# A change to a kernel

A Trainium2 kernel in Tile. Each change is traced through the code before it is run; then its result is given, and at the end why.

## The inputs

From the reference program:

~~~python
D_MODEL = 1024
BATCH = 1
SEQ = 512
DEPTH = 1
D_CONV = 512
CONV_K = 3
N_HEADS = 8
HEAD_DIM = 64
D_ATTN = N_HEADS * HEAD_DIM
N_IDX_HEADS = 8
IDX_DIM = 64
TOPK_MAX = 256
Q_BLOCK = 128
N_BUCKETS = 32
MAX_EXACT = 16
MAX_DISTANCE = 128
D_FF = -(-8 * D_MODEL // (3 * 256)) * 256
EPS = 1e-6
PROJ_SIZES = (
    D_CONV, D_CONV, D_CONV,
    D_ATTN, HEAD_DIM, HEAD_DIM,
    N_IDX_HEADS * IDX_DIM, IDX_DIM,
    N_IDX_HEADS,
    D_MODEL, D_MODEL,
)
N_PROJ = int(sum(PROJ_SIZES))
PROJ_SPLITS = [int(v) for v in np.cumsum(PROJ_SIZES)[:-1]]
QK_NOPE_DIM = 64
QK_ROPE_DIM = 32
V_HEAD_DIM = 64
Q_LORA_RANK = 384
KV_LORA_RANK = 256
ROPE_BASE = 10000.0
QK_DIM = QK_NOPE_DIM + QK_ROPE_DIM
ATTN_WIDTH = N_HEADS * V_HEAD_DIM
CONV_CHANNELS = 512
CONV_KERNEL = 31
N_GROUPS = 4
EXPERTS_PER_GROUP = 8
TOP_K_IN_GROUP = 2
D_EXPERT = 128
SPLIT_POINTS = tuple(int(v) for v in np.cumsum([Q_LORA_RANK, KV_LORA_RANK, QK_ROPE_DIM, 2 * CONV_CHANNELS]))
def setup_inputs(seed=0):
    out = dict(first_inputs(seed))
    for name, value in second_inputs(seed + 1).items():
        if name != "x":
            out[name + "_2"] = value
    return out
def setup_inputs(seed=0):
    import zlib
    import numpy as np
    out = dict(_drawn_inputs(seed))
    spreads = {}
    factors = {'b_gate': 8.0,
     'g_ffn': 3.578,
     'ada_b_2': 3.328,
     'norm1_g_2': 8.0,
     'norm2_g_2': 5.184,
     'q_norm_g_2': 8.0,
     'kv_norm_g_2': 8.0,
     'conv_b_2': 8.0,
     'conv_ln_g_2': 8.0,
     'conv_ln_b_2': 8.0,
     'router_group_b_2': 8.0,
     'router_expert_b_2': 7.902,
     'final_norm_g_2': 2.764}
    for name, (base, spread) in spreads.items():
        noise = np.random.default_rng([zlib.crc32(name.encode()), seed]).standard_normal(out[name].shape)
        drawn = base * np.exp(spread * noise) if base else spread * noise
        out[name] = __import__('jax').numpy.asarray(drawn.astype(out[name].dtype))
    for name, factor in factors.items():
        out[name] = (out[name] * factor).astype(out[name].dtype)
    return out
~~~

## The kernel

This version passes the check below. Parts that the changes do not touch are left out, as marked.

~~~python
import math
from contextlib import ExitStack, nullcontext
from itertools import chain
import numpy as np
import concourse.bass as bass
import concourse.tile as tile
from concourse import mybir
F32 = mybir.dt.float32
F32R = mybir.dt.float32r
I32 = mybir.dt.int32
ACT = mybir.ActivationFunctionType
ALU = mybir.AluOpType
AX = mybir.AxisListType
PSUM = bass.MemoryType.PSUM
P = 128
S = 512
D = 1024
NB = 4
# ... lines 19 to 22 left out
NG = 16 + 8
# ... lines 24 to 30 left out
UQ = {}
TAG = 6
GV = 3
LNG = ()
GCN = 12
GLA = (2, 1, 0, 0, 0, 0, 0, 0)
CO = (0, 0, 0, 1, 1, 1, 1, 1)
HIN = 1
PV1 = ()
PV2 = (0, 2)
# ... lines 41 to 47 stand in the diff
KS = 0
NDEF = 5
SE = 0
CB = 48
KAE = 0
RAE = 0
QKE = ()
HP = ()
LC = 1
NH = 7
# ... lines 58 to 64 left out
GB1 = (1, 1, 1, 1, 1, 1, 1, 1, 0, 0)
NGA = 4
SC = (4, 4, 4, 4)
TOP = 3
GA1 = (0, 0, 0, 1, 0, 1, 0, 1, 1, 0)
NW = 9
NCH = 2
LOOP = 16
LF = True
NX = 15
# ... lines 75 to 81 stand in the diff
EXA = (0, 0, 0, 3)
EXP = (3, 0, 0, 3, 3, 3, 5, 6)
BF16 = mybir.dt.bfloat16
def tile_blocks(W, cols, K, mc):
    W = W[:, cols]
    M = W.shape[1] // P
    return np.ascontiguousarray(
        W.reshape(K, P, M // mc, mc, P).transpose(2, 1, 3, 0, 4))
def fcol(v):
    return np.ascontiguousarray(v.reshape(-1, P).T)
def rel_bucket_np(n):
    n = np.maximum(n, 0)
    large = 16 + (np.log(np.maximum(n, 1).astype(np.float32) / np.float32(16))
                  / np.float32(math.log(8)) * np.float32(16)).astype(np.int32)
    return np.where(n < 16, n, np.minimum(large, 31))
# ... lines 97 to 109 left out
def arrays(i):
    a = {}
    cat = np.concatenate
    a["xT"] = np.ascontiguousarray(i["x"][0].T.reshape(DB, P, S).transpose(1, 0, 2))
    W = i["w_in"][0]
    r = np.arange
# ... lines 116 to 118 left out
    a["w_vi"] = np.ascontiguousarray(
        cat([W[:, 2112:2176], W[:, 2752:2760]], 1).reshape(DB, P, 72).transpose(1, 0, 2))
# ... lines 121 to 127 left out
    a["w_ya"] = tile_blocks(i["w_branch_a"][0], r(D), 4, 2)
    a["w_yb"] = tile_blocks(i["w_branch_b"][0], r(D), 4, 2)
    a["w_o1"] = tile_blocks(i["w_out"][0], r(D), DB, 1)
    g, u = i["w_ffn_gate"][0], i["w_ffn_up"][0]
    gu = np.stack([g.reshape(D, FB, P), u.reshape(D, FB, P)], 2).reshape(D, 2 * FB * P)
    a["w_gu"] = tile_blocks(gu, r(2 * FB * P), DB, 1)
    dn = i["w_ffn_down"][0]
    a["w_dn"] = np.stack([tile_blocks(dn[h * 1408:(h + 1) * 1408], r(D), 11, 1) for h in range(2)])
    cw = i["conv_w"][0]
    a["vec1"] = cat([fcol(i["g_mix"][0]), fcol(i["b_gate"][0]),
                     np.ascontiguousarray(cw.T.reshape(4, P, 3).transpose(1, 0, 2)).reshape(P, 12),
                     fcol(i["g_ffn"][0]), fcol(i["g_final"])], 1)
    a["rel"] = np.ascontiguousarray(i["rel_bias"])
# ... lines 141 to 157 left out
    a["w_uv"] = np.ascontiguousarray(
        kv[:, cat([r(128 * h + 64, 128 * h + 128) for h in range(8)])].reshape(2, P, 512).transpose(1, 0, 2))
    a["w_oa"] = tile_blocks(i["w_o_attn_2"][0], r(D), 4, 2)
    a["w_co"] = tile_blocks(i["w_conv_out_2"][0], r(D), 4, 2)
    a["w_o2"] = tile_blocks(i["w_out_2"][0], r(D), DB, 1)
    a["ada"] = np.ascontiguousarray(i["ada_w_2"][0].reshape(DB, P, 6, D).transpose(2, 0, 1, 3))
    a["wr"] = np.ascontiguousarray(
        cat([i["router_group_w_2"][0], i["router_expert_w_2"][0]], 1).reshape(DB, P, 36).transpose(1, 0, 2))
    a["br"] = np.ascontiguousarray(cat([i["router_group_b_2"][0], i["router_expert_b_2"][0]]).reshape(1, 36))
    eg = i["expert_w_gate_2"][0].reshape(32, DB, P, P)
    eu = i["expert_w_up_2"][0].reshape(32, DB, P, P)
    ed = i["expert_w_down_2"][0].reshape(32, P, D)
    a["we"] = cat([cat([eg, eu], 3).transpose(0, 2, 1, 3).reshape(32, P, 2 * D), ed], 2)
    pos = i["positions_2"].reshape(1, S)
    a["pos"] = np.ascontiguousarray(pos)
    a["posc"] = np.ascontiguousarray(pos.reshape(NB, P).T)
    cw = i["conv_w_2"][0]
    a["vec2"] = cat([fcol(i["norm1_g_2"][0]), fcol(i["norm2_g_2"][0]), fcol(i["q_norm_g_2"][0]),
                     fcol(i["kv_norm_g_2"][0]),
                     np.ascontiguousarray(cw.T.reshape(4, P, 31).transpose(1, 0, 2)).reshape(P, 124),
                     fcol(i["conv_b_2"][0]), fcol(i["conv_ln_g_2"][0]), fcol(i["conv_ln_b_2"][0]),
                     fcol(i["c_2"][0]), fcol(i["ada_b_2"][0]), fcol(i["final_norm_g_2"])], 1)
    cst = np.zeros((P, 896), np.float32)
    cst[:, :128] = np.eye(P)
    cst[:, 128:256] = 1.0 / D
# ... lines 183 to 189 stand in the diff
    mc[:, 40:72] = 2048.0 - 64.0 - mc[:, 8:40]
# ... lines 191 to 199 stand in the diff
    rc[64:, 0] = np.tile(inv, 4)
    rc[64:96, 1] = 0.25
    rc[64:96, 2] = np.float32(math.pi / 2)
    rc[64:, 3] = 1.0
    rc[96:112, 3] = -1.0
    a["rc"] = rc
    oh = np.zeros((32, 640), np.float32)
    d = 511 - r(640)
    oh[rel_bucket_np(d), r(640)] = 1.0
    a["oh"] = oh
    return a
def build(tc, A, out, taps=None):
    nc = tc.nc
    ctx = ExitStack()
    E = ctx.enter_context
    kpool = E(tc.tile_pool(name="kp", bufs=1))
    dram = E(tc.tile_pool(name="dr", bufs=1, space=bass.MemoryType.DRAM))
    xpool = E(tc.tile_pool(name="x", bufs=1, reuse_waits="tile"))
    wpool = E(tc.tile_pool(name="w", bufs=1))
    psp = E(tc.tile_pool(name="ps", bufs=1, space=PSUM))
    lpool_cm = tc.tile_pool(name="l", bufs=1, side="right")
    lpool = lpool_cm.__enter__()
    epool_cm = tc.tile_pool(name="e", bufs=1)
    epool = epool_cm.__enter__()
    V, G = nc.vector, nc.gpsimd
    TT, STT, TS = V.tensor_tensor, V.scalar_tensor_tensor, V.tensor_scalar
    act = nc.scalar.activation
    mm = nc.tensor.matmul
    keep = tc.keep_in_program_order
# ... lines 229 to 233 left out
    EARLY = {"xg", "q", "sc", "mk", "cv", "e", "p", "mA", "hid", "rt", "yc", "lat", "qn", "kn", "kp", "k", "u", "qa", "ka", "q2", "cm", "vv", "ad", "ho"}
    late = []
    def blk(name, dt=F32):
        if late:
            return late[0].tile([P, S], dt, tag="t", bufs=3, name=name)
        pool, tag = (lpool, "b") if name in LATE else (epool, "c") if name in EARLY else (epool, "d") if name in MID else (lpool, "t")
        return pool.tile([P, S], dt, tag=tag, bufs=BUFS[tag], name=name)
    def psum(tag, name=None):
        return psp.tile([P, S], F32, tag=tag, bufs={"mm": 3, "lg": 2, "tp": 2, "po": 1}[tag],
                        name="p" + (name or tag))
    def raw_tile(name="raw", dt=F32):
        return wpool.tile([P, D], dt, tag="w", bufs=NW, name=name)
    def f(t):
        return t.bitcast(F32)
    def const(name, shape, dt=F32, src=None):
        t = kpool.tile(list(shape), dt, name=name)
        nc.sync.dma_start(t, A[name] if src is None else src)
        return t
    vec = const("vec1", (P, NV1))
    cst = kpool.tile([P, 384], F32, name="cst")
    ident, ones = cst[:, 0:128], cst[:, 128:256]
    one1 = kpool.tile([P, P], F32, name="one1")
    G.memset(one1, 1.0)
# ... lines 257 to 262 left out
    def split(v, hi, lo, scale=None, eng=None):
        if scale is None:
            act(hi, v, ACT.Copy)
            (eng or V).tensor_tensor(lo, v, f(hi), ALU.subtract)
        else:
            act(hi, v, ACT.Copy, scale=scale)
            STT(lo, v, scale, f(hi), ALU.mult, ALU.subtract)
    def pair_of(name):
        return blk(name, F32R), blk(name, F32R)
    def spill(t):
        d = dram.tile([P, S], F32, name="spill%d" % len(spills))
# ... lines 274 to 285 left out
    def wsplit(raw, n, eng=None):
        wh, wl = raw_tile("wh", F32R), raw_tile("wl", F32R)
        act(wh[:, :n], raw[:, :n], ACT.Copy)
        (eng or G).tensor_tensor(wl[:, :n], raw[:, :n], f(wh[:, :n]), ALU.subtract)
# ... lines 290 to 298 left out
    def dense(name, K, xs, evac, src=None, m0=0, lead=0, eng=None, raws=None,
              loaded=None):
        src = A[name] if src is None else src
        C, _, mc = src.shape[:3]
        c0 = lead // mc
        if lead:
            ws, pss = [], []
            for c in range(c0):
                raw = raws[c] if raws else wload(src[c].rearrange("p m k c -> p (m k c)"), mc * K * P)
                if loaded:
                    loaded(c, raw)
                w = wsplit(raw, mc * K * P, eng)
                for j in range(mc):
# ... lines 312 to 324 left out
        for c in range(c0, C):
            w = src[c].rearrange("p m k c -> p (m k c)")
            if K <= DB:
                raw = wload(w, mc * K * P)
                if loaded:
                    loaded(c, raw)
                wh, wl = wsplit(raw, mc * K * P)
                for j in range(mc):
                    ps = psum("mm", name)
                    mm3(ps, wh, wl, j * K * P, K, xs)
                    evac(m0 + c * mc + j, ps)
# ... lines 336 to 361 left out
    def four(name="r4"):
        return kpool.tile([P, NB], F32, tag="r4", bufs=12, name=name)
    def spread(r4, out=None):
        dg = blk("s")
        ps = psum("tp", "spread")
        for b in range(NB):
            o = slice(b * P, (b + 1) * P)
            TS(dg[:, o], ident, r4[:, b:b + 1], None, ALU.mult)
            mm(ps[:, o], one1, dg[:, o])
        out = blk("s") if out is None else out
        act(out, ps, ACT.Copy)
        return out
    def rstd_of(ms, scale=1.0, out=None):
        a = four()
        TS(a, ms[:, :NB], scale, EPS, ALU.mult, ALU.add)
        return spread(rsqrt4(a, four), out)
    class Ssq:
        def __init__(self, eng=None):
            self.acc, self.eng = None, eng or V
        def add(self, t, scale=1.0, pin=False):
            sq = blk("sq" if self.acc else "acc")
            i = act(sq, t, ACT.Square, scale=scale)
            if pin:
                keep(i)
            if self.acc is None:
                self.acc = sq
            else:
                self.eng.tensor_tensor(self.acc, self.acc, sq, ALU.add)
        def done(self, t=None):
            ps = psum("tp", "ssq")
            t = self.acc if t is None else t
            for b in range(NB):
                mm(ps[:, b:b + 1], t[:, b * P:(b + 1) * P], ones[:, 0:1])
            return ps
    def x_tile(name):
        return xpool.tile([P, D], F32, tag="x", bufs=4, name=name)
    x = []
    for k in range(DB // 2):
        t = x_tile("x")
        x += [t[:, :S], t[:, S:]]
    first = []
    for k in range(DB):
        nc.sync.dma_start(x[k], A["xT"][:, k])
        if k in (0, 2, 4):
            first.append(wload(A["w_qk"][k // 2].rearrange("p m k c -> p (m k c)"), D))
# ... lines 407 to 410 left out
    xg = []
    ik, kk, iqs, qs = [], [], [], []
    g = dense("w_qk", DB, xg, lambda m, ps: ev_qk(m, ps), src=A["w_qk"][0:NDEF], lead=3, eng=V, raws=first)
    next(g)
    ssq = Ssq(V if SE else G)
    for k in range(DB):
        a = pair_of("xg")
        split(x[k], *a, scale=vcol("g_mix", k))
        xg.append(a)
        ssq.add(x[k], pin=k < KS)
# ... lines 421 to 424 left out
    def norm_h():
        for k in range(DB):
            t = blk("t")
            STT(t, x[k], vcol("g_mix", k), r, ALU.mult, ALU.mult)
            a = pair_of("h")
            split(t, *a, eng=G if k % 2 else V)
            h.append(a)
    def ev_qk(m, ps):
# ... lines 433 to 436 left out
        if m in (0, 5):
# ... lines 438 to 440 left out
            split(ps, *a, scale=s)
            return
        for j in range(2):
            d, p = blk("q", F32R), ps[64 * j:64 * j + 64]
            (iqs if m < 5 else qs).append(d)
            act(d[0:64], p, ACT.Copy)
# ... lines 447 to 456 left out
    act(vi[:72], ps[:72], ACT.Copy)
# ... lines 458 to 461 left out
    iw = kpool.tile([P, NB, 8], F32, name="iw")
    pv = ps[:, :288].rearrange("p (b c) -> p b c", b=NB)
    act(vi_, pv[:, :, 0:64], ACT.Copy)
    TS(iw, pv[:, :, 64:72], float(8 ** -0.5 * 64 ** -0.5), None, ALU.mult)
    sc, mk = {}, {}
    def score(b, i):
# ... lines 468 to 477 left out
        STT(acc, rl[:, :W], iw[:, b, i:i + 1], cmask[:, S - W:] if i == 0 else acc, ALU.mult, ALU.add)
    def topk(b, j):
        W = (b + 1) * P
        acc = sc[b][:, :W]
        m8 = kpool.tile([P, 8], F32, name="m8", tag="m8", bufs=2)
        keep(V.max(m8, acc))
        keep(V.match_replace(acc, m8, acc, -3e38))
        if j == 15:
            mk[b] = blk("mk")[:, :W]
            TS(mk[b], acc, -2e38, -NEG, ALU.is_gt, ALU.mult)
# ... lines 488 to 500 left out
    TS(mk[0], cmask[:, 384:], -1.0, None, ALU.mult)
    oh, bs = raw_tile("oh")[:32, :640], raw_tile("bs")[:8, :640]
    nc.sync.dma_start(oh, A["oh"])
    rel = const("rel", (32, 8))
    bd = dram.tile([8, 640], F32, name="bd")
    for o, n in ((0, 512), (512, 128)):
        ps = psum("tp")
        mm(ps[:8, :n], rel, oh[:, o:o + n])
        TS(bs[:, o:o + n], ps[:8, :n], -1.0, None, ALU.mult)
    nc.sync.dma_start(bd, bs)
    bt = dram.tile([8, P, S], F32, name="bt")
    nc.sync.dma_start(bt, bass.AP(tensor=bd.tensor, offset=bd.offset + 127,
                                    ap=[[640, 8], [-1, P], [1, S]]))
    vec2 = const("vec2", (P, NV2))
    rc = const("rc", (P, 4))
# ... lines 516 to 527 stand in the diff
        j, w = divmod(m, 3)
        if w == 0:
            cs["c"] = blk("t")
            act(cs["c"], ps, ACT.Copy)
        elif w == 1:
            u = blk("u")
            TT(u, ps, cs["c"], ALU.mult)
            y = blk("t")
            cw = V1["conv_w"] + 3 * j
            act(y, u, ACT.Copy, scale=vec[:, cw + 2:cw + 3])
            for s in (1, 2):
                STT(y[:, s:], u[:, :S - s], vec[:, cw + 2 - s:cw + 3 - s], y[:, s:], ALU.mult, ALU.add)
# ... lines 540 to 583 left out
    def ada(g, k):
        if k == 0:
            ad[:] = [blk("ad"), blk("ad")]
        if k < DB:
            raw = wload(A["ada"][g, k], D)
            for q, t in enumerate(ad):
                o = slice(q * S, (q + 1) * S)
                if k == 0:
                    TS(t, raw[:, o], cact[:, :1], None, ALU.mult)
                else:
                    STT(t, raw[:, o], cact[:, k:k + 1], t, ALU.mult, ALU.add)
# ... lines 595 to 599 left out
        act(rs[:64], ps[:64], ACT.Copy)
        for q in range(2):
            nc.sync.dma_start(adad[g:g + 1, q * S:(q + 1) * S], rs[32 * q:32 * q + 1])
        rt = blk("t")
        nc.sync.dma_start(rt[:8, :P], adad[g].rearrange("(a b) -> a b", b=P))
        pt = psum("lg", "adat")
        nc.tensor.transpose(pt[:, :8], rt[:8, :P], ident[:8, :8])
        TT(adac[:, 8 * g:8 * g + 8], pt[:, :8], vcol2("ada_b", 8 * g, 8), ALU.add)
    adad = dram.tile([6, D], F32, name="adad")
    adas = Tasks(*[(ada, g, k) for g in range(6) for k in range(DB + 1)])
    mx, sm, ri = (kpool.tile([P, 8, NB], F32, name=n) for n in ("mx", "sm", "ri"))
    ex, pos_ = {}, {}
    def softmax(h_, b):
        e, r = ex[h_][b], ri[:, h_, b:b + 1]
        act(e, e, ACT.Exp, scale=-1.0, bias=mx[:, h_, b:b + 1], accum_out=sm[:, h_, b:b + 1])
        V.reciprocal(r, sm[:, h_, b:b + 1])
        (G if b in NP else V).tensor_scalar(e, e, r, None, ALU.mult)
    NP = ()
    def head_out(j, po, hi, lo, c=0):
        a, b = slice(64 * j, 64 * j + 64), slice(64 - 64 * j, 128 - 64 * j)
        t = blk(HON)
        act(t[a, c:], po[b, c:], ACT.Copy)
        TT(t[a, c:], po[a, c:], t[a, c:], ALU.add)
        if c:
            act(t[a, :c], po[a, :c], ACT.Copy)
        act(hi[a], t[a], ACT.Copy)
        HO.tensor_tensor(lo[a], t[a], f(hi[a]), ALU.subtract)
    HO = G if HO1 else V
    def copy(v, a, b):
        if v:
            V.tensor_copy(a, b)
        else:
            act(a, b, ACT.Copy)
    strips = {}
    def logits1(h_, b):
        if b == 0:
            for i in range(h_ if h_ else 0, min(h_ + STA, 8)):
                if i not in strips:
                    strips[i] = blk("st")
# ... lines 639 to 647 left out
        G.tensor_tensor(e, strips[h_][:, S - W:], mk[b], ALU.add)
        V.tensor_tensor_reduce(e, ps[:, :W], e, 1.0, 3e38, ALU.add, ALU.min, mx[:, h_, b:b + 1])
    ahl = []
    def values1(h_, s):
# ... lines 652 to 656 left out
        pt = psum("tp")
        for b in range(s, NB):
            nc.tensor.transpose(pt[:, b * P:(b + 1) * P], e[b][:, s * P:(s + 1) * P], ident)
        pts[s] = blk("p")
        o = s * P
        copy(s in PV1, pts[s][:, o:], pt[:, o:])
# ... lines 663 to 669 left out
        if s == NB - 1:
            head_out(j, po, *ahl[h_ // 2], P)
            ex.pop(h_)
# ... lines 673 to 692 left out
    def ev_yb(m, ps):
        t = gate(8 + m)
        TT(t, ps, t, ALU.mult)
        G.tensor_tensor(t, t, mA[m], ALU.add)
# ... lines 697 to 702 left out
    def ev_o(m, ps):
        TT(x[m], ps, x[m], ALU.add)
        ssq.add(x[m])
        a = pair_of("xg")
        split(x[m], *a, scale=vcol("g_ffn", m))
# ... lines 708 to 713 left out
    def rope_tables():
        rt = blk("rt")
        ang, kk, q = blk("t"), blk("t"), slice(64, P)
        posb = blk("posb", I32)
        nc.sync.dma_start(posb, A["pos"].broadcast_to([P, S]))
        V.tensor_copy(rt[q], posb[q])
        TS(ang[q], rt[q], rc[q, 0:1], None, ALU.mult)
        TS(kk[q], ang[q], 1 / (2 * math.pi), rc[q, 1:2], ALU.mult, ALU.add)
        TS(kk[q], kk[q], MAG, MAG, ALU.add, ALU.subtract)
        for cc in (C1, C2, C3):
            STT(ang[q], kk[q], -cc, ang[q], ALU.mult, ALU.add)
        TS(ang[q], ang[q], rc[q, 2:3], 3.1415925, ALU.add, ALU.min)
        TS(ang[q], ang[q], -3.1415925, None, ALU.max)
        act(rt[q], ang[q], ACT.Sin)
        TS(rt[q], rt[q], rc[q, 3:4], None, ALU.mult)
        return rt
    def masks():
        posb = blk("posb", I32)
        nc.sync.dma_start(posb, A["pos"].broadcast_to([P, S]))
        def parts(src, n):
            o = []
            for s, op in ((12, ALU.arith_shift_right), (4095, ALU.bitwise_and)):
                t = blk("t", I32)[:, :n]
                TS(t, src, s, None, op)
# ... lines 738 to 741 left out
        kh_, kl_ = parts(posb, S)
        qh_, ql_ = parts(posc, NB)
        o = []
        for b in range(NB):
            d = blk("t")
            TS(d, kh_, qh_[:, b:b + 1], 4096.0, ALU.subtract, ALU.mult)
            STT(d, kl_, ql_[:, b:b + 1], d, ALU.subtract, ALU.add)
            if b % 2 == 0:
                m = blk("mk").bitcast(BF16)
            o.append(m[:, b % 2 * S:(b % 2 + 1) * S])
            TS(o[b], d, 0.0, -NEG, ALU.is_gt, ALU.mult)
        return o
    gs1 = kpool.tile([P, 8], F32, name="gs1")
    xg = []
    s1, s2 = Ssq(G), Ssq(G)
    r = None
    for half in range(2):
        hid = []
        st = {}
        def ev_gu(m, ps):
            t = blk("t")
            if m % 2 == 0:
                TT(t, ps, r, ALU.mult)
                act(t, t, ACT.Silu)
                G.tensor_tensor(t, t, r, ALU.mult)
                st["g"] = t
            else:
                TT(t, ps, st["g"], ALU.mult)
                a = pair_of("h" if len(hid) < NH else "h1" if len(hid) < NH1 else "hid")
                split(t, *a)
                hid.append(a)
        if half == 0:
            with soon(1):
                r = rstd_of(ssq.done(), out=blk("m2"))
        if half == 0:
            keep(act(cact, vcol2("c", 0, 8), ACT.Silu))
# ... lines 778 to 784 stand in the diff
        def ev_d(m, ps):
            TT(x[m], ps, x[m], ALU.add)
            if half:
                a = pair_of("xg")
                split(x[m], *a, scale=gs1[:, m:m + 1])
                xg.append(a)
                s1.add(x[m])
                s2.add(x[m], scale=vcol("g_final", m))
        if half:
            STT(gs1, adac[:, 8:16], 1.0, vcol2("norm1_g", 0, 8), ALU.add, ALU.mult)
# ... lines 795 to 805 left out
    def rope(ps, d):
# ... lines 807 to 809 left out
        (V if RAE else G).tensor_tensor(d[lo_], d[lo_], b[lo_], ALU.add)
    def ev_lat(m, ps):
        t = blk("lat")
        if m < NL:
            if LC:
                act(t, ps, ACT.Copy)
# ... lines 816 to 818 left out
        else:
            act(t, ps, ACT.Copy)
# ... lines 821 to 825 left out
        if m in (0, 3):
            ssl[m] = Ssq(G)
        ssl[m // 3 * 3].add(lat[m])
    def lat_norm(first, n, g, o, neg):
        with soon(3):
            r = rstd_of(ssl[first].done(), D / (n * P))
        g = vcol2(g, 0, n)
        if neg:
            TS(g, g, -sc_, None, ALU.mult)
        for j in range(n):
            t = lat[first + j]
            STT(t, t, g[:, j:j + 1], r, ALU.mult, ALU.mult)
            o.append(pair_of("qn" if neg else "kn"))
            split(t, *o[j])
    shc = kpool.tile([P, NL], F32, name="shc")
    def shift(c, raw):
        t = blk("t")[:, :P]
        TS(t, raw[:, :P], adac[:, :1], None, ALU.mult)
        for k in range(1, DB):
            STT(t, raw[:, k * P:(k + 1) * P], adac[:, k:k + 1], t, ALU.mult, ALU.add)
        ps = psum("lg", "shift")
        mm(ps[:, :1], t, one1[:, :1])
        act(shc[:, c:c + 1], ps[:, :1], ACT.Copy)
    g = dense("w_lat", DB, xg, ev_lat, src=A["w_lat"][0:NL], lead=3, loaded=shift)
    next(g)
    with soon(0):
        ps1, ps2 = s1.done(), s2.done()
        t = four()
        TS(t, ps1[:, :NB], EPS, EPS * EPS, ALU.mult, ALU.add)
# ... lines 855 to 857 left out
    for k in range(DB):
        t = blk("t")
        STT(t, x[k], gs1[:, k:k + 1], r12, ALU.mult, ALU.mult)
        a, b = pair_of("h")
        act(a, t, ACT.Identity, bias=adac[:, k:k + 1])
        STT(b, t, adac[:, k:k + 1], f(a), ALU.add, ALU.subtract)
# ... lines 864 to 870 left out
    def tap31(y, u, j, k):
        s = 30 - k
        w = vcol2("conv_w", 31 * j + k)
        if s == 0:
            keep(TS(y, u, w, vcol2("conv_b", j), ALU.mult, ALU.add))
        else:
            keep(STT(y[:, s:], u[:, :S - s], w, y[:, s:], ALU.mult, ALU.add))
# ... lines 878 to 887 left out
    def beside(i):
# ... lines 889 to 893 left out
        if i == XD:
            r1 = rstd_of(ps1)
            for k in range(DB):
                STT(x[k], x[k], vcol("g_final", k), r1, ALU.mult, ALU.mult)
    go(dense("w_cv2", DB, h, ev_cv2), beside)
    def values_in():
        wh, wl = wsplit(wload(A["w_uv"].rearrange("p k c -> p (k c)"), 1024), 1024)
        for b in range(NB):
            ps = psum("mm", "v")
            n = 0
            for i, w in ((0, wh), (1, wh), (0, wl)):
                for k in range(2):
                    mm(ps, kn[k][i][:, b * P:(b + 1) * P], w[:, k * S:(k + 1) * S],
# ... lines 907 to 909 left out
            act(vh[b], ps, ACT.Copy)
    vh = []
    qa, ka, ks, qq = [], [], {}, {}
    def ev_q(m, ps):
        t = blk("qa")
        act(t, ps, ACT.Copy)
        rope(t, t)
        qa.append(t)
    def keys():
        wk = wsplit(wload(A["w_uk"][0].rearrange("p m k c -> p (m k c)"), 1024), 1024)
        for i in range(4):
            ps = psum("mm", "k")
            mm3(ps, *wk, i * 2 * P, 2, kn)
            for j in range(2):
                t = blk("ka")
                act(t[:64], ps[64 * j:64 * j + 64], ACT.Copy)
                if KAE:
                    act(t[lo_], kp[0][lo_], ACT.Copy)
                else:
                    G.tensor_copy(t[lo_], kp[0][lo_])
# ... lines 930 to 943 left out
    def values2(h_, s):
# ... lines 945 to 949 left out
        pt = psum("tp")
# ... lines 951 to 1002 left out
    NP, HO = NP2, (G if HO2 else V)
# ... lines 1004 to 1021 left out
    def ev_oa(m, ps):
        g = gate(m)
        TT(g, ps, g, ALU.mult)
        G.tensor_tensor(g, g, mA[m], ALU.add)
        a = mgp.tile([P, S], F32R, tag="mg", bufs=16, name="mg"), mgp.tile([P, S], F32R, tag="mg", bufs=16, name="mg")
# ... lines 1027 to 1029 left out
    mx = E(tc.tile_pool(name="mx", bufs=1, reuse_waits="tile"))
    mgp_cm = tc.tile_pool(name="mg", bufs=1, reuse_waits="tile")
    mgp = mgp_cm.__enter__()
    gs2 = kpool.tile([P, 8], F32, name="gs2")
    STT(gs2, adac[:, 32:40], 1.0, vcol2("norm2_g", 0, 8), ALU.add, ALU.mult)
    pt = psum("lg", "rows")
    nc.tensor.transpose(pt[:8, :P], adac[:, 40:48], ident)
    rt = blk("t")
    act(rt[:8, :P], pt[:8, :P], ACT.Copy)
    rowd = dram.tile([8, P], F32, name="rowd")
    nc.sync.dma_start(rowd, rt[:8, :P])
    def row(c, out):
        for q in range(2):
            dg = blk("s")
            pt = psum("lg", "row")
            for k in range(4):
                o = slice(k * P, (k + 1) * P)
                TS(dg[:, o], ident, c[:, 4 * q + k:4 * q + k + 1], None, ALU.mult)
                mm(pt[:, o], one1, dg[:, o])
            act(out[:, q * S:(q + 1) * S], pt, ACT.Copy)
    pb = psum("lg", "rb")
    for k in range(DB):
        t = blk("t")[:, :P]
        TS(t, one1, adac[:, 24 + k:25 + k], None, ALU.mult)
        mm(pb[:, :36], t, wr[:, k], start=(k == 0), stop=(k == DB - 1))
    rb = kpool.tile([P, 36], F32, name="rb")
    TT(rb, pb[:, :36], br, ALU.add)
    TT(wr, wr, gs2.unsqueeze(2).to_broadcast([P, DB, 36]), ALU.mult)
    ml, mr = [], []
# ... lines 1059 to 1063 left out
    def third():
        i = nt[0] % (NX + NR + NW + NM)
        nt[0] += 1
        if i < NX:
            return mx.tile([P, D], F32, tag="we", bufs=NX, name="we")
        if i < NX + NR:
            return mr[0].tile([P, D], F32, tag="we", bufs=NR, name="we")
        if i < NX + NR + NW:
            return raw_tile("we")
        return ml[0].tile([P, D], F32, tag="we", bufs=NM, name="we")
    def load(src, j, after=False):
        w = third()
        d = keep(nc.sync.dma_start(w, src[:, j * D:(j + 1) * D]))
# ... lines 1077 to 1081 left out
    def more(n, after=False):
# ... lines 1083 to 1089 left out
    mr.append(E(tc.tile_pool(name="mr", bufs=1, side="right", reuse_waits="tile")))
    late.append(mr[0])
    xp_cm = tc.tile_pool(name="xp", bufs=1, reuse_waits="tile")
    xp = xp_cm.__enter__()
    htok = dram.tile([S, D], F32, name="htok")
    acc = dram.tile([S, D], F32, name="acc")
    ssq = Ssq()
    x3t = []
    gt2r = mr[0].tile([P, D], F32, name="gt2r")
    pr = psum("po", "router")
    lgf, pss = [], []
    def ev_o2(m, ps):
        if m == DB - 1:
            lgf.append(x_tile("lgf"))
            act(lgf[0][:36, :S], pr[0:36], ACT.Copy)
        STT(x[m], ps, adac[:, 16 + m:17 + m], x[m], ALU.mult, ALU.add)
        if m == 3:
            nc.sync.dma_start(gt2r, rowd.rearrange("a b -> (a b)").unsqueeze(0).broadcast_to([P, D]))
        if m < DB - 1:
            ssq.add(x[m])
            if m == DB - 2:
                sm1 = four()
                TS(sm1, ssq.done()[:, :NB], EPS, None, ALU.add)
# ... lines 1113 to 1119 left out
        pt = psum("lg", "x3t")
        for b in range(NB):
            nc.tensor.transpose(pt[:, b * P:(b + 1) * P], x[m][:, b * P:(b + 1) * P], ident)
        if m % 2 == 0:
            x3t.append(xp.tile([P, NB, 2 * P], F32, tag="x3t", bufs=2, name="x3t"))
        act(x3t[-1][:, :, m % 2 * P:(m % 2 + 1) * P], pt.rearrange("p (b c) -> p b c", b=NB), ACT.Copy)
        if m % 2:
            for d in (htok, acc):
                nc.sync.dma_start(d.rearrange("(b p) c -> p b c", p=P)[:, :, (m - 1) * P:(m + 1) * P], x3t[-1])
    o2 = dense("w_o2", DB, mg, ev_o2, lead=3, loaded=lambda c, raw: more(EXP[c]))
    next(o2)
    go(o2)
# ... lines 1132 to 1138 stand in the diff
    lgs = lgf[0][:36, S:]
    TT(lgs, pr[64:100], lgf[0][:36, :S], ALU.add)
    pl = psum("tp", "logits")
# ... lines 1142 to 1148 stand in the diff
        if "t" not in of or of["o"] + n > D:
            of["t"], of["o"] = of["new"](), 0
        o = of["o"]
        of["o"] = o + n
        t = of["t"][:, o:o + n]
        if dt != F32:
            t = t.bitcast(dt)
        return t if len(shape) == 1 else t.rearrange(
            "p (a b) -> p a b" if len(shape) == 2 else "p (a b c) -> p a b c" if len(shape) == 3
            else "p (a b c d) -> p a b c d", **dict(zip("abcd"[1:len(shape)], shape[1:])))
    rl = sm_(NB, 36)
    for b in range(NB):
        STT(rl[:, b], pl[:, b * 36:(b + 1) * 36], r4[:, b:b + 1], rb, ALU.mult, ALU.add)
    def bc(t, n):
        return t.unsqueeze(len(t.shape)).to_broadcast(list(t.shape) + [n])
    def first_max(v, n, prio):
        m, oh_, c = sm_(NB), sm_(NB, n), sm_(NB)
        V.tensor_reduce(m, v, AX.X, ALU.max)
        TT(oh_, v, bc(m, n), ALU.is_equal)
        TT(oh_, oh_, prio.unsqueeze(1).to_broadcast([P, NB, n]), ALU.mult)
        V.tensor_reduce(c, oh_, AX.X, ALU.max)
        TT(oh_, oh_, bc(c, n), ALU.is_equal)
        return m, oh_
    gm, og = first_max(rl[:, :, 0:4], 4, moec[:, 4:8])
    ge, gv, d = (kpool.tile([P, *n], F32, name=c) for c, n in (("ge", [NB, 4]), ("gv", [NB]), ("dw", [NB])))
    TT(ge, rl[:, :, 0:4], bc(gm, 4), ALU.subtract)
    act(ge, ge, ACT.Exp)
    ex = sm_(NB, 4, 8)
    TT(ex, rl[:, :, 4:36].rearrange("p b (g e) -> p b g e", g=4), bc(og, 8), ALU.mult)
    es = sm_(NB, 8)
    V.tensor_reduce(es, ex.rearrange("p b g e -> p b e g"), AX.X, ALU.add)
    m1, o1 = first_max(es, 8, moec[:, 0:8])
    e2 = sm_(NB, 8)
    STT(e2, o1, NEG, es, ALU.mult, ALU.add)
    m2_, o2_ = first_max(e2, 8, moec[:, 0:8])
    TT(d, m2_, m1, ALU.subtract)
    act(d, d, ACT.Exp)
    a12, aa = sm_(2, NB, 32), sm_(NB, 32, dt=BF16)
    for j, o in enumerate((o1, o2_)):
        TT(a12[:, j].rearrange("p b (g e) -> p b g e", g=4), bc(og, 8),
# ... lines 1189 to 1195 stand in the diff
    for b in range(NB):
        o = pc[:, b * 32:(b + 1) * 32]
        mm(o, oneb, sh, start=True, stop=False)
        for c in range(b):
            mm(o, oneb, aa[:, c], start=False, stop=False)
        mm(o, trib, aa[:, b], start=False, stop=True)
    nx = kpool.tile([32, P], BF16, name="nx")
    u = sm_(P)[:32]
    keep(TS(u, pc[:32, 128:256], 1.0, 1.0 / 64, ALU.max, ALU.mult))
    TS(u, u, -0.508, MAG, ALU.add, ALU.add)
    TS(nx, u, -MAG, None, ALU.add)
# ... lines 1207 to 1209 left out
    def eb(t):
        return t.unsqueeze(1).to_broadcast([P, NB, 32])
    pf, far, g = sm_(NB, 32), sm_(32), sm_(NB, 32)
    keep(TT(pf, pos, eb(moec[:, 8:40]), ALU.add))
    keep(STT(far, cx[:, :32], 64.0, moec[:, 40:72], ALU.mult, ALU.add))
    keep(STT(g, pos, 63.5, eb(far), ALU.is_gt, ALU.mult))
    keep(TT(pf, pf, g, ALU.add))
    t, sl = sm_(2, NB, 32), sm_(8)
    for j in range(2):
        keep(TT(t[:, j], a12[:, j], pf, ALU.mult))
    keep(V.tensor_reduce(sl.rearrange("p (a b) -> p a b", a=2), t, AX.X, ALU.add))
    sf, sp = sm_(8), sm_(8)
# ... lines 1222 to 1247 stand in the diff
        V.reciprocal(gv, gv)
        w1 = sm_(NB, of=late_)
        TS(w1, d, 1.0, None, ALU.add)
        V.reciprocal(w1, w1)
        TT(rec[:, 0:4, 0], w1, gv, ALU.mult)
        TT(rec[:, 4:8, 0], rec[:, 0:4, 0], d, ALU.mult)
        for j in range(2):
            V.tensor_copy(rec[:, 4 * j:4 * j + 4, 1], r4)
        for i in range(3):
# ... lines 1257 to 1259 left out
        val = sm_(8, NG, 6, dt=BF16, of=last_)
        pw = psum("lg", "weights")
        for j in range(2):
            q = slice(j * NB, (j + 1) * NB)
            with tc.issue_after(rows.ins):
                TT(val[:, q], bc(grp[:, q], 6), rb3[:, q].rearrange("p a b c -> p a (b c)").unsqueeze(2)
                   .to_broadcast([P, NB, NG, 6]), ALU.mult)
            for i in range(j * NB, (j + 1) * NB):
                mm(pw[:, :NG * 6], col[:, i], val[:, i].rearrange("p a b -> p (a b)"), start=(i == 0), stop=(i == 7))
        pw = pw[:, :NG * 6].rearrange("p (g b c) -> p g b c", b=3, c=2)
# ... lines 1270 to 1279 stand in the diff
        V.tensor_copy(ci[:, :32], cx[:, 32:64])
        t = sm_(16, 32, dt=BF16, of=last_)
        with tc.issue_after(last.ins):
            TT(t, ci[:, :32].unsqueeze(1).to_broadcast([P, 16, 32]), bc(moec[:, 72:88], 32), ALU.is_le)
        ef = sm_(16, of=last_)
        V.tensor_reduce(ef, t, AX.X, ALU.add)
        TS(ef, ef, 31.0, None, ALU.min)
        V.tensor_copy(ei[:, 0:16], ef)
        TS(ci[:, 32:33], ci[:, 31:32], 1.0, None, ALU.max)
        V.tensor_copy(ei[:, 16:17], ci[:, 32:33])
# ... lines 1290 to 1305 stand in the diff
            for j in range(4):
                k, o = 4 * q + j, slice(j * P, j * P + n)
                nc.tensor.transpose(pt[:, o], xg[:n, k * P:(k + 1) * P], ident[:n, :n])
            for j in range(4):
                k, o = 4 * q + j, slice(j * P, j * P + n)
                if j % 2:
                    act(xt[:, k, :n], pt[:, o], ACT.Identity, scale=gs2[:, k:k + 1], bias=adac[:, 24 + k:25 + k])
                else:
                    TS(xt[:, k, :n], pt[:, o], gs2[:, k:k + 1], adac[:, 24 + k:25 + k], ALU.mult, ALU.add)
        return xt
    def hidden(ws, xt, st):
        n = rows_of(ws)
        pg = psum("lg")
        for k in range(DB):
            for j, w in enumerate(ws):
                mm(pg[64 * j:min(64 * j + 64, n), :256], xt[:, k, 64 * j:min(64 * j + 64, n)],
# ... lines 1322 to 1328 stand in the diff
        pt = psum("tp")
        nc.tensor.transpose(pt[:, :n], hs[:n, 1], ident[:n, :n])
        ht = mr[0].tile([P, P], F32, tag="ht", bufs=2, name="ht")
        V.tensor_copy(ht[:, :n], pt[:, :n])
        for q in range(2):
            py = psum("mm")
            for j, w in enumerate(ws):
                o = slice(64 * j, min(64 * j + 64, n))
                mm(py[o], ht[:, o], w[2][:, q * S:(q + 1) * S])
            TT(y[:n, q * S:(q + 1) * S], py[:n], gt2r[:n, q * S:(q + 1) * S], ALU.mult)
    def add(ws, hs, dst):
        n = rows_of(ws)
        y = x_tile("y")
        down(ws, hs, y)
        nc.gpsimd.indirect_dma_start(
            out=acc, out_offset=bass.IndirectOffsetOnAxis(ap=dst[:n], axis=0),
            in_=y[:n], in_offset=None, bounds_check=S - 1, oob_is_err=False, compute_op=ALU.add)
    def further(t):
        ev = nc.sync.value_load(ei[0:1, bass.ds(t, 1)], min_val=0, max_val=31)
        src = A["we"][bass.ds(ev, 1)].rearrange("o p n -> p (o n)")
        return [[load(src, j) for j in range(3)]]
    seq = list(range(FUR)) + [16] + list(range(FUR, 16))
    xgs, xts, hss, wes = {}, {}, {}, {}
    def weights(i, after=True):
        g = seq[i]
        if g == 16:
            wes[i] = further(0)
# ... lines 1356 to 1365 stand in the diff
    def inputs(i):
        g = seq[i]
        xts[i] = features(64 if g == 16 else PR, xgs.pop(i), slt[:, g])
    ohs, ys = [], []
    def keep_on_chip(i):
# ... lines 1371 to 1377 stand in the diff
            o = slice(q * S, (q + 1) * S)
            split(y[:PR, o], yh[:PR, o], yl[:PR, o])
        ohs.append(oh)
        ys.append((yh, yl))
    def loop():
        for j in range(LOOP + 1, 17):
# ... lines 1384 to 1399 stand in the diff
            weights(i)
        hss[i] = hidden(wes[i], xts.pop(i), slt[:, seq[i]])
# ... lines 1402 to 1413 stand in the diff
        loop()
    fin = []
    for b in range(NB):
        fin.append(mr[0].tile([P, D], F32, tag="we", bufs=NR, name="fin"))
        (nc.scalar if FQ and b % 2 else nc.sync).dma_start(fin[b], acc[b * P:(b + 1) * P])
    def place(b):
        t = fin[b]
        for q in range(2):
            o = slice(q * S, (q + 1) * S)
            ps = psum("mm")
            for i in range(NCH):
                for y in ys[i]:
                    mm(ps, ohs[i][:PR, b], y[:PR, o], start=(i == 0 and y is ys[0][0]),
                       stop=(i == NCH - 1 and y is ys[i][1]))
            TT(t[:, o], ps, t[:, o], ALU.add)
    for g in FGR:
        n = len(g)
        ms = mr[0].tile([P, n], F32, tag="ms%d" % n, bufs=2, name="ms")
        tg = {}
        for j, b in enumerate(g):
            place(b)
            act(x_tile("sq"), fin[b], ACT.Square, accum_out=ms[:, j:j + 1])
            if FM[b] != "s":
                tg[b] = mr[0].tile([P, D], F32, tag="we", bufs=NR, name="tg")
                (G if FM[b] in "pq" else V).tensor_tensor(tg[b], fin[b], gfr, ALU.mult)
        TS(ms, ms, 1.0 / D, EPS, ALU.mult, ALU.add)
        r = rsqrt4(ms, lambda: mr[0].tile([P, n], F32, tag="rs%d" % n, bufs=6, name="rs"))
        for j, b in enumerate(g):
            t, c = fin[b], r[:, j:j + 1]
            if FM[b] == "s":
                STT(t, t, c, gfr, ALU.mult, ALU.mult)
            elif FM[b] in "qw":
                t = tg[b]
                TS(t, t, c, None, ALU.mult)
            else:
                t = tg[b]
                act(t, t, ACT.Copy, scale=c)
            (nc.scalar if FQ and b % 2 else nc.sync).dma_start(out[b * P:(b + 1) * P], t)
    ctx.close()
def kernel(**inputs):
# ... lines 1454 to 1456 left out
    arrs = arrays({n: np.asarray(v) for n, v in inputs.items()})
    args = {n: nc.dram_tensor("in_" + n, a.shape, mybir.dt.from_np(a.dtype), kind="ExternalInput").ap()
            for n, a in arrs.items()}
    out = nc.dram_tensor("out_0", (S, D), F32, kind="ExternalOutput").ap()
# ... lines 1461 to 1463 left out
    return r.results[0]["out_0"].reshape(1, S, D)
~~~

## The check

Each version is built for the chip and then run in the instruction-level simulator with its race detector on. The run must end, and the outputs must be finite and agree with the reference within bounds. A version can fail by a data race, a semaphore race, a deadlock, NaN or inf, wrong values, a read of memory that it has not written, or a refusal by the build. The simulator fills memory that was never written with NaN and refuses most reads of bytes that still belong to an earlier tile. Tile gives a tile its slot at its first write; tiles of one tag take their slots in the order in which the code first writes them, while other ready work may be reordered; a deadlock over slots is found when the kernel is built.

## Change 1, to the kernel above

~~~diff
--- before.py
+++ after.py
@@ -41,7 +41,6 @@
 NB_ = 16
 ND_ = 12
 NH1 = 11
-TKA = 1
 FGR = ((0, 1), (2, 3))
 FM = "spqp"
 FQ = 1
@@ -75,7 +74,7 @@
 NR = 8
 NM = 7
 NQ = 3
-AHEAD = 2
+AHEAD = 3
 FUR = 10
 FLY = 3
 AD = (1, 1, 2, 2)
@@ -183,7 +182,7 @@
     cst[:, 256:384] = r(P)[:, None] < r(P)[None, :]
     cst[:, 768:896] = np.where(r(P)[None, :] <= r(P)[:, None], 0.0, NEG)
     a["cst"] = cst
-    mc = np.zeros((P, 296), np.float32)
+    mc = np.zeros((P, 288), np.float32)
     mc[:, 0:8] = 8.0 - r(8)
     j = r(32) // 8 % 2
     mc[:, 8:40] = 128.0 * (r(32) // 16 * 8 + r(32) % 8) + 64.0 * j - (64 - CB) * j
@@ -191,9 +190,9 @@
     mc[:, 72:88] = r(16)
     mc[:, 88:112] = r(NG)
     mc[:, 112:240] = r(P)
-    mc[:, 240:264] = np.stack([r(P)[:, None] + 0 * r(8), r(P)[:, None] * 0 + r(8) % NB, np.ones((P, 8))],
-                              2).reshape(P, 24)
-    mc[0, 264:296] = (64 - CB) * j
+    mc[:, 240:256] = np.stack([r(P)[:, None] + 0 * r(8), r(P)[:, None] * 0 + r(8) % NB - NB],
+                              2).reshape(P, 16)
+    mc[0, 256:288] = (64 - CB) * j
     a["moec"] = mc
     inv = (np.float32(10000.0) ** (-r(0, 32, 2, dtype=np.float32) / np.float32(32))).astype(np.float32)
     rc = np.zeros((P, 4), np.float32)
@@ -516,12 +515,12 @@
     posc = const("posc", (P, NB), I32)
     br = const("br", (P, 36), src=A["br"].broadcast_to([P, 36]))
     wr = const("wr", (P, DB, 36))
-    moec = const("moec", (P, 296))
+    moec = const("moec", (P, 288))
     adac = kpool.tile([P, 48], F32, name="adac")
     cact = kpool.tile([P, DB], F32, name="cact")
     trib, oneb = (kpool.tile([P, P], BF16, name=n) for n in ("trib", "oneb"))
     tri2 = kpool.tile([32, 64], BF16, name="tri2")
-    moeb = kpool.tile([P, 208], BF16, name="moeb")
+    moeb = kpool.tile([P, 200], BF16, name="moeb")
     cs = {}
     chl = []
     def ev_cv(m, ps):
@@ -778,7 +777,7 @@
             keep(G.tensor_copy(trib, cst[:, 256:384]))
             G.tensor_copy(tri2[:, :32], cst[:32, 256:288])
             G.tensor_tensor(tri2[:, 32:], cst[:32, 256:288], cst[:32, :32], ALU.add)
-            G.tensor_copy(moeb, moec[:, 88:296])
+            G.tensor_copy(moeb, moec[:, 88:288])
             G.memset(oneb, 1.0)
         go(dense("w_gu", DB, h, ev_gu, src=A["w_gu"][half * 22:(half + 1) * 22]),
            lambda i: adas.run(AD[2 * half]))
@@ -1132,7 +1131,7 @@
     xp_cm.__exit__(None, None, None)
     mgp_cm.__exit__(None, None, None)
     ml.append(E(tc.tile_pool(name="ml", bufs=1, reuse_waits="tile")))
-    slots = dram.tile([NG * P, 4], F32, name="slots")
+    slots = dram.tile([NG * P, 3], F32, name="slots")
     a = four()
     TT(a, pss[1][:, :NB], pss[0], ALU.add)
     r4 = rsqrt4(a, four)
@@ -1142,7 +1141,11 @@
     for b in range(NB):
         nc.tensor.transpose(pl[:, b * 36:(b + 1) * 36], lgs[:, b * P:(b + 1) * P], ident[:36, :36])
     more(NX + NR + NW - len(we))
-    small = {"new": lambda: ml[0].tile([P, D], F32, tag="q", bufs=NQ, name="q")}
+    xgb = [ml[0].tile([P, D], F32, name="xg%d" % i) for i in range(NQ)]
+    for t in xgb:
+        G.memset(t, 0.0)
+    free = xgb[:0:-1]
+    small = {"new": lambda: free.pop()}
     late_, last_ = {"new": lambda: x_tile("col")}, {"new": lambda: x_tile("cmp")}
     def sm_(*shape, dt=F32, of=small):
         n = int(np.prod(shape)) // (2 if dt == BF16 else 1)
@@ -1189,7 +1192,7 @@
            o.unsqueeze(2).to_broadcast([P, NB, 4, 8]), ALU.mult)
     TT(aa, a12[:, 0], a12[:, 1], ALU.add)
     pc = psum("tp", "counts")
-    sh = moeb[:, 176:208]
+    sh = moeb[:, 168:200]
     mm(pc[:32, 128:256], sh, oneb, start=True, stop=False)
     for c in range(NB):
         mm(pc[:32, 128:256], aa[:, c], oneb, start=False, stop=(c == NB - 1))
@@ -1222,26 +1225,23 @@
     TS(sf, sl, 1.0 / P, -0.498, ALU.mult, ALU.add)
     TS(sf, sf, MAG, MAG, ALU.add, ALU.subtract)
     STT(sp, sf, -float(P), sl, ALU.mult, ALU.add)
-    it24, it128, pb1 = moeb[:, 0:24], moeb[:, 24:152], moeb[:, 152:176].rearrange("p (a c) -> p a c", c=3)
+    it24, it128, pb1 = moeb[:, 0:24], moeb[:, 24:152], moeb[:, 152:168].rearrange("p (a c) -> p a c", c=2)
     grp, col = sm_(8, NG, dt=BF16, of=late_), sm_(8, P, dt=BF16, of=late_)
-    val = sm_(8, NG, 3, dt=BF16)
+    val = sm_(8, NG, 2, dt=BF16)
     TT(grp, it24.unsqueeze(1).to_broadcast([P, 8, NG]), bc(sf, NG), ALU.is_equal)
     pt = psum("lg", "slots")
     for j in range(2):
         q = slice(j * NB, (j + 1) * NB)
-        TT(val[:, q], bc(grp[:, q], 3), pb1[:, q].unsqueeze(2).to_broadcast([P, NB, NG, 3]), ALU.mult)
+        TT(val[:, q], bc(grp[:, q], 2), pb1[:, q].unsqueeze(2).to_broadcast([P, NB, NG, 2]), ALU.mult)
         for i in range(j * NB, (j + 1) * NB):
             TS(col[:, i], it128, sp[:, i:i + 1], None, ALU.is_equal)
-            mm(pt[:, :NG * 3], col[:, i], val[:, i].rearrange("p a b -> p (a b)"), start=(i == 0), stop=(i == 7))
-    pt = pt[:, :NG * 3].rearrange("p (g c) -> p g c", c=3)
-    slt = kpool.tile([P, NG, 4], F32, name="slt")
-    sidx = kpool.tile([P, NG, 2], I32, name="sidx")
-    u = sm_(NG, 3, of=late_)
+            mm(pt[:, :NG * 2], col[:, i], val[:, i].rearrange("p a b -> p (a b)"), start=(i == 0), stop=(i == 7))
+    pt = pt[:, :NG * 2].rearrange("p (g c) -> p g c", c=2)
+    slt = kpool.tile([P, NG, 3], F32, name="slt")
+    sidx = kpool.tile([P, NG], I32, name="sidx")
     tk = sm_(NG, of=late_)
-    keep(act(tk, pt[:, :, 0], ACT.Copy)) if TKA else keep(V.tensor_copy(tk, pt[:, :, 0]))
-    rows = STT(sidx[:, :, 0], pt[:, :, 1], float(P), tk, ALU.mult, ALU.add)
-    V.tensor_copy(u, pt)
-    STT(slt[:, :, 0], u[:, :, 1], float(P), u[:, :, 0], ALU.mult, ALU.add)
+    keep(TS(tk, pt[:, :, 0], float(S), None, ALU.add))
+    rows = STT(sidx, pt[:, :, 1], float(P), tk, ALU.mult, ALU.add)
     def rest_of_slots():
         rec, rb3 = sm_(8, 2, of=late_), sm_(8, 3, 2, dt=BF16, of=late_)
         V.tensor_reduce(gv, ge, AX.X, ALU.add)
@@ -1270,10 +1270,8 @@
         v = sm_(NG, 3, 2, of=late_)
         V.tensor_copy(v, pw)
         TT(v[:, :, 1], v[:, :, 1], v[:, :, 2], ALU.add)
-        TT(slt[:, :, 2:4], v[:, :, 0], v[:, :, 1], ALU.add)
-        STT(slt[:, :, 1], u[:, :, 2], -float(S), slt[:, :, 0], ALU.mult, ALU.add)
-        TS(slt[:, :, 1], slt[:, :, 1], float(S), None, ALU.add)
-        return V.tensor_copy(sidx[:, :, 1], slt[:, :, 1])
+        TT(slt[:, :, 1:3], v[:, :, 0], v[:, :, 1], ALU.add)
+        return V.tensor_copy(slt[:, :, 0], sidx)
     ei = kpool.tile([P, 17], I32, name="ei")
     def further_tiles(last):
         ci = sm_(33, of=last_)
@@ -1290,16 +1288,15 @@
     PR = 64 + CB
     def rows_of(ws):
         return PR if len(ws) == 2 else 64
-    def gather(si_, n):
-        xg = ml[0].tile([P, D], F32, tag="q", bufs=NQ, name="xg")
+    def gather(xg, si_, n):
         nc.gpsimd.indirect_dma_start(
             out=xg[:n], out_offset=None, in_=htok,
-            in_offset=bass.IndirectOffsetOnAxis(ap=si_[:n, 0:1], axis=0))
+            in_offset=bass.IndirectOffsetOnAxis(ap=si_[:n], axis=0), bounds_check=S - 1, oob_is_err=False)
         return xg
     def features(n, xg, st):
         for q in range(2):
             o = slice(q * S, (q + 1) * S)
-            act(xg[:n, o], xg[:n, o], ACT.Copy, scale=st[:n, 3:4])
+            act(xg[:n, o], xg[:n, o], ACT.Copy, scale=st[:n, 2:3])
         xt = x_tile("xt").rearrange("p (k t) -> p k t", k=DB)
         for q in range(2):
             pt = psum("tp")
@@ -1322,7 +1319,7 @@
                    w[k // 4][:, k % 4 * 256:(k % 4 + 1) * 256], start=(k == 0), stop=(k == DB - 1))
         hs = mr[0].tile([P, 2, P], F32, tag="hs", bufs=2, name="hs")
         act(hs[:n, 0], pg[:n, 0:128], ACT.Silu)
-        STT(hs[:n, 1], pg[:n, 128:256], st[:n, 2:3], hs[:n, 0], ALU.mult, ALU.mult)
+        STT(hs[:n, 1], pg[:n, 128:256], st[:n, 1:2], hs[:n, 0], ALU.mult, ALU.mult)
         return hs
     def down(ws, hs, y):
         n = rows_of(ws)
@@ -1356,10 +1353,11 @@
             return
         more(6 * g + 6 - len(we), after)
         wes[i] = [[we[n, j] for j in range(3)] for n in (2 * g, 2 * g + 1)]
-    def fetch_rows(g):
-        return gather(sidx[:, g], 64 if g == 16 else PR)
+    def fetch_rows(i):
+        g = seq[i]
+        return gather(xgb[i % NQ], sidx[:, g:g + 1], 64 if g == 16 else PR)
     for i in range(AHEAD):
-        xgs[i] = fetch_rows(seq[i])
+        xgs[i] = fetch_rows(i)
     last = rest_of_slots()
     further_tiles(last)
     more(NM, True)
@@ -1371,7 +1369,7 @@
         g = seq[i]
         oh = blk("oh", F32R).rearrange("p (b t) -> p b t", b=NB)
         for b in range(NB):
-            TS(oh[:PR, b], it128[:PR], float(P * b), slt[:PR, g, 1:2], ALU.add, ALU.is_equal)
+            TS(oh[:PR, b], it128[:PR], float(P * b), slt[:PR, g, 0:1], ALU.add, ALU.is_equal)
         y, yh, yl = x_tile("y"), raw_tile("yh", F32R), raw_tile("yl", F32R)
         down(wes.pop(i), hss.pop(i), y)
         for q in range(2):
@@ -1384,16 +1382,16 @@
             weights(j, LF)
         ntl = nc.values_load(ei[0:1, 16:17], min_val=1, max_val=16)
         with tc.For_i(1, ntl) as t:
-            st = mr[0].tile([P, 4], F32, name="lsl")
+            st = mr[0].tile([P, 3], F32, name="lsl")
             nc.sync.dma_start(st[:64], slots[bass.ds(16 * P + 64 * t, 64)])
-            ix = mr[0].tile([P, 2], I32, name="lix")
-            V.tensor_copy(ix[:64], st[:64, 0:2])
+            ix = mr[0].tile([P, 1], I32, name="lix")
+            V.tensor_copy(ix[:64], st[:64, 0:1])
             w = further(t)
-            add(w, hidden(w, features(64, gather(ix, 64), st), st), ix[:, 1:2])
+            add(w, hidden(w, features(64, gather(xgb[0], ix, 64), st), st), ix)
     inputs(0)
     for i in range(17):
         if i + AHEAD < 17:
-            xgs[i + AHEAD] = fetch_rows(seq[i + AHEAD])
+            xgs[i + AHEAD] = fetch_rows(i + AHEAD)
         if i == 10:
             keep(nc.sync.dma_start(slots[16 * P:].rearrange("(g p) c -> p g c", p=P), slt[:, 16:]))
         if i not in wes:
@@ -1402,12 +1400,12 @@
         if i < 16:
             inputs(i + 1)
         if i == 17 - NCH:
-            gfr = ml[0].tile([P, D], F32, tag="q", bufs=NQ, name="gfr")
+            gfr = xgb[(i + 2) % NQ]
             row(vcol2("g_fin", 0, 8), gfr)
         if i == LOOP:
             loop()
         if i < 17 - NCH:
-            add(wes.pop(i), hss.pop(i), sidx[:, seq[i], 1:2])
+            add(wes.pop(i), hss.pop(i), sidx[:, seq[i]:seq[i] + 1])
         else:
             keep_on_chip(i)
     if LOOP == 17:
~~~

### Trace

1. The diff, hunk by hunk.
- `TKA` removed; `AHEAD` 2 to 3 (`NQ` stays 3).
- `mc`/`moec` 296 to 288 columns, `moeb` 208 to 200; the token table has pairs (partition, `block - NB`) in 240:256; the shift row moves to 256:288.
- DRAM `slots` and `slt` go from 4 to 3 columns.
- Tag "q" replaced by three fixed tiles `xgb`, zeroed on GpSimd; `small` draws from `free = xgb[:0:-1]`.
- `sh` moves to `moeb[:, 168:200]`; `pb1`, `val`, `pt` go from 3 to 2 components; `sidx` becomes [P, NG]; `tk` is computed on VectorE; `u` removed.
- `rest_of_slots` writes `slt[:, :, 1:3]` and `slt[:, :, 0]`.
- `gather` takes its tile and gains `bounds_check=S - 1, oob_is_err=False`; `st` columns shift down by one.
- `fetch_rows(i)` uses `xgb[i % NQ]`; the loop gathers into `xgb[0]`; `gfr` is `xgb[(i + 2) % NQ]`; `add` takes `sidx[:, g:g+1]`.

2. Constants. `moeb` is `moec[:, 88:288]`, 200 columns. `mc` 240:256 is `moeb` 152:168, 16 values, 8 pairs: matches `pb1`. `mc` 256:288 is `moeb` 168:200: matches `sh`. The values 0..127 and -4..-1 are exact in bf16.

3. Slot index. A filled slot has `pt` = (p, b-4): `tk` = p+512, `sidx` = 128(b-4)+p+512 = 128b+p, the token. An empty slot has (0, 0): `sidx` = 512 > `S - 1`, outside the bounds of both gather and scatter. The old scatter index was 512 for empty slots too. `TS(tk, pt...)` and `STT(sidx, pt, P, tk)` each take one PSUM input. `slt[:, :, 0]` is the float copy of `sidx`; `keep_on_chip` compares it with `it128 + 128b`, at most 511, so 512 selects nothing. Columns 1 and 2 carry weight and `r4`, and `hidden` reads 1:2, `features` 2:3. Consistent.

4. Does `free.pop()` run dry? `xgb[:0:-1]` is `[xgb[2], xgb[1]]`; pops give `xgb[1]`, then `xgb[2]`. Float columns taken through `small`:
- `rl` 144; `first_max` n=4: 24 (168); `ex` 128 (296); `es` 32 (328); `first_max` 40 (368); `e2` 32 (400); `first_max` 40 (440).
- `a12` 256 (696); `aa` 64 (760); `u` 128 (888); `pf` 128 (1016).
- `far` 32 exceeds 1024 and opens `xgb[2]`: 32; `g` 128 (160); `t` 256 (416); `sl` 8, `sf`, `sp` 16 (440); `val` 8·24·2/2 = 192 (632).
Lines 1207 to 1209 are left out; the printed requests fit two tiles with 392 columns spare.

5. Do the early gathers overwrite scratch that is still read? `fetch_rows(0..2)` now fill `xgb[0]`, `xgb[1]`, `xgb[2]` before `rest_of_slots()`. That function reads `gv`, `ge`, `d`, `sidx` (kpool), `r4` (`four()`), `grp`, `col`, `rec`, `rb3`, `w1`, `v` (`late_`), `pw` (PSUM) and its own `val` (`last_`). `further_tiles` reads `cx`, `moec` and `last_` tiles. `cx` is defined in the left-out lines; the old version's two gathers into tag "q" with three slots already took the first scratch tile's slot. The second scratch tile is newly overwritten; its printed contents are `far`, `g`, `t`, `sl`, `sf`, `sp`, `val`, all last read before `rows`. Tile orders each gather after those reads.

6. Rotation, with the order fetch(i+3), hidden(i), inputs(i+1).
- `inputs(0)` reads `xgb[0]`; i=0 fetches trip 3 into `xgb[0]`, then `inputs(1)` reads `xgb[1]`.
- i=1 fetches trip 4 into `xgb[1]`, read already in i=0.
- i=7 fetches trip 10 (g=16, 64 rows) into `xgb[1]`; trip 7 was read at i=6.
- i=13 fetches trip 16 into `xgb[1]`, the last fetch.
- i=15 = 17-`NCH`: `inputs(16)` reads `xgb[1]`; `gfr` = `xgb[17 % 3]` = `xgb[2]`, last read by `inputs(14)`. `row` writes all 1024 columns; the loop uses only `xgb[0]`, last read by `inputs(15)`.
No tile is refilled before its read, and fixed tiles add no slot waits.

7. What do empty rows hold? Before, an empty slot gathered token 0. Now the row is not filled from `htok`; the memset shows it is meant to keep its contents. The Trainium skill does not say what an out-of-range gather row receives, so the trace follows retention. `xgb[0]` holds zeros. `xgb[1]` and `xgb[2]` hold scratch written after the memset. Then `act(xg[:n, o], xg[:n, o], ACT.Copy, scale=st[:n, 2:3])` scales by the slot's `r4`, which is 0 for an empty slot because no `col` row together with its `grp` selects it. Finite times 0 gives 0, and stays 0 on later trips; NaN times 0 would give NaN.

8. Can the scratch be non-finite as fp32? Unwritten parts are zero from the memset (`u` partitions 32 and up, columns 1016:1024, columns from 632).
- `rl`, `ex`, `es`, maxima: finite logits. `e2` adds `NEG`, a finite mask value as its use in `cst` and `-NEG` shows.
- One-hots, `a12`, `pf`, `g`, `t`, `sl`, `sf`, `sp`: small numbers. `u` holds `MAG`-sized values.
- `aa` and `val` are bf16 bitcasts. An fp32 word takes sign and exponent from its upper half, itself a finite bf16: 0, 1 in `aa`; 0 or -4..-1 in `val`. The exponent is never all ones.
So trips 1 and 2 multiply finite stale data by 0.

9. Downstream of an empty row: `xt` holds the `adac` bias, `hs[:, 1]` is scaled by weight 0, `y` is 0. `add` drops it by `bounds_check`; `place` multiplies it by a zero one-hot, and 0·0 is finite. Rows empty on a later trip hold earlier scaled tokens, finite, and are again scaled by 0. In the loop, `ix` is 512 for empty slots through `st[:64, 0:1]`, and `xgb[0][:64]` is fully written.

10. Ordering and space. The memsets run on GpSimd, the first scratch writes on VectorE, the gathers on the GpSimd DMA queue, all on pool tiles that Tile tracks. With `tk` computed on VectorE, `pt` has only VectorE readers. `xgb` takes 3 × 4 KiB per partition, the same as tag "q" with `bufs=NQ`; `moec`, `moeb`, `slt` and `sidx` shrink. The `slots` store copies `slt[:, 16:]`, all three columns written by `rest_of_slots`.

11. Weighing. No fault is certain. The riskiest new access is the in-place scale in `features` of rows that the bounded gather does not fill; `G.memset(t, 0.0)` makes those bytes written, and the zero `r4` in `st[:n, 2:3]` cancels them. A lesser risk is `cx`, whose definition is left out. The forecast is a pass.

Verdict before the run: it passes the check (chance of passing: 77 in 100).

### Result

The version passed the check. It also gave the right result on a Trainium2 chip.

## Why change 1 passed

A near version read memory that it had not written, or went out of bounds:

~~~text
RuntimeError: Attempt to read data for sbuf tensor slt_9350 (id: 1506) accessed memory that's partially uninitialized
~~~

From that version to this one:

~~~diff
--- before.py
+++ after.py
@@ -1132,5 +1132,5 @@
     mgp_cm.__exit__(None, None, None)
     ml.append(E(tc.tile_pool(name="ml", bufs=1, reuse_waits="tile")))
-    slots = dram.tile([NG * P, 4], F32, name="slots")
+    slots = dram.tile([NG * P, 3], F32, name="slots")
     a = four()
     TT(a, pss[1][:, :NB], pss[0], ALU.add)
@@ -1238,5 +1238,5 @@
             mm(pt[:, :NG * 2], col[:, i], val[:, i].rearrange("p a b -> p (a b)"), start=(i == 0), stop=(i == 7))
     pt = pt[:, :NG * 2].rearrange("p (g c) -> p g c", c=2)
-    slt = kpool.tile([P, NG, 4], F32, name="slt")
+    slt = kpool.tile([P, NG, 3], F32, name="slt")
     sidx = kpool.tile([P, NG], I32, name="sidx")
     tk = sm_(NG, of=late_)
@@ -1271,5 +1271,5 @@
         V.tensor_copy(v, pw)
         TT(v[:, :, 1], v[:, :, 1], v[:, :, 2], ALU.add)
-        TT(slt[:, :, 2:4], v[:, :, 0], v[:, :, 1], ALU.add)
+        TT(slt[:, :, 1:3], v[:, :, 0], v[:, :, 1], ALU.add)
         return V.tensor_copy(slt[:, :, 0], sidx)
     ei = kpool.tile([P, 17], I32, name="ei")
@@ -1297,5 +1297,5 @@
         for q in range(2):
             o = slice(q * S, (q + 1) * S)
-            act(xg[:n, o], xg[:n, o], ACT.Copy, scale=st[:n, 3:4])
+            act(xg[:n, o], xg[:n, o], ACT.Copy, scale=st[:n, 2:3])
         xt = x_tile("xt").rearrange("p (k t) -> p k t", k=DB)
         for q in range(2):
@@ -1320,5 +1320,5 @@
         hs = mr[0].tile([P, 2, P], F32, tag="hs", bufs=2, name="hs")
         act(hs[:n, 0], pg[:n, 0:128], ACT.Silu)
-        STT(hs[:n, 1], pg[:n, 128:256], st[:n, 2:3], hs[:n, 0], ALU.mult, ALU.mult)
+        STT(hs[:n, 1], pg[:n, 128:256], st[:n, 1:2], hs[:n, 0], ALU.mult, ALU.mult)
         return hs
     def down(ws, hs, y):
@@ -1383,5 +1383,5 @@
         ntl = nc.values_load(ei[0:1, 16:17], min_val=1, max_val=16)
         with tc.For_i(1, ntl) as t:
-            st = mr[0].tile([P, 4], F32, name="lsl")
+            st = mr[0].tile([P, 3], F32, name="lsl")
             nc.sync.dma_start(st[:64], slots[bass.ds(16 * P + 64 * t, 64)])
             ix = mr[0].tile([P, 1], I32, name="lix")
~~~

The place most easily broken is the slot table `slt`. The change drops one index column, yet the store `nc.sync.dma_start(slots[16 * P:].rearrange("(g p) c -> p g c", p=P), slt[:, 16:])` copies every column of groups 16 to 23. The rule comes from the check and its message: every byte that a store like this one reads must have been written, whether or not it is used later.

Here `slt` is `[P, NG, 3]`. `V.tensor_copy(slt[:, :, 0], sidx)` writes column 0 and `TT(slt[:, :, 1:3], ...)` writes columns 1 and 2, so nothing is left unwritten.

The near version kept `[P, NG, 4]` and wrote `slt[:, :, 0]` and `slt[:, :, 2:4]`, so column 1 had no writer. Its message names `slt_9350` as "partially uninitialized" but not the reader. The reader is likely that store, the only printed read of `slt` that spans column 1. The kernel before the change had four columns too, and `STT(slt[:, :, 1], u[:, :, 2], ...)` filled the column.

The other exposed place is the empty gather rows with index 512. `G.memset(t, 0.0)` makes them written, and the zero scale in `features` cancels them. A version without the memset: not run.

The trace in hindsight. The forecast was right. Step 10 decided it: the `slots` store copies `slt[:, 16:]`, "all three columns written"; steps 6 to 8 closed rotation and empty rows.

Steps 4, 5 and 8 rested on left-out lines (the definitions of `cx`, `pos` and `NEG`). Step 5's appeal to the old tag "q" closes nothing: a rotating slot waits for its last reader, while a fixed tile is overwritten in program order. Step 7 assumed that out-of-range rows keep their contents.

The pass and the chip run settle, for these inputs, that `free.pop()` does not run dry, that the early gathers do no harm through `cx`, and that empty rows bring no NaN.

To carry over. When a change drops or merges a column of a record tile, list the writer of each remaining column and compare it with the widest read, such as a DMA that copies the whole record.
